# A change to a kernel

A Trainium2 kernel in raw Bass. Each change is traced through the code before it is run; then its result is given, and at the end why.

## The inputs

From the reference program:

~~~python
D_MODEL = 1024
BATCH = 1
SEQ = 256
DEPTH = 2
N_MIXERS = 2
N_LAYERS_A = (DEPTH + 1) // 2
N_LAYERS_B = DEPTH // 2
A_HEADS = 4
A_QK_DIM = D_MODEL // (2 * A_HEADS)
A_V_DIM = D_MODEL // A_HEADS
A_CHUNK = 128
A_HQ = A_HEADS * A_QK_DIM
A_HV = A_HEADS * A_V_DIM
A_IN_COLS = 2 * A_HQ + 2 * A_HV + 2 * A_HEADS
B_HEADS = 8
B_HEAD_DIM = D_MODEL // (2 * B_HEADS)
B_V_DIM = 2 * B_HEAD_DIM
B_ROT_DIM = B_HEAD_DIM // 4
ROPE_THETA = 500000.0
Q_BLOCK = 128
B_IN_COLS = 3 * D_MODEL
N_EXPERTS = 16
N_GROUPS = 4
EXPERTS_PER_GROUP = N_EXPERTS // N_GROUPS
TOP_K = 2
D_EXPERT = 512
MOE_BLOCK = 128
EPS = 1e-6
RW_HEADS = 8
RW_HEAD = 64
RW_DIM = RW_HEADS * RW_HEAD
RW_LORA_W = 64
RW_LORA_A = 64
RW_LORA_G = 128
RW_SPLITS = [RW_DIM, 2 * RW_DIM, 3 * RW_DIM, 3 * RW_DIM + RW_LORA_W,
             3 * RW_DIM + RW_LORA_W + RW_LORA_A]
SG_GROUPS = 4
SG_CHUNK = 128
SG_GROUP_DIM = 128
SG_DIM = SG_GROUPS * SG_GROUP_DIM
AB_IN_DIM = AB_SHIFT_DIM + 2 * SG_DIM
MLA_HEADS = 16
def setup_inputs(seed=0):
    out = dict(first_inputs(seed))
    for name, value in second_inputs(seed + 1).items():
        if name != "x":
            out[name + "_2"] = value
    return out
def setup_inputs(seed=0):
    import zlib
    import numpy as np
    out = dict(_drawn_inputs(seed))
    spreads = {}
    factors = {'a_h_norm': 3.146,
     'b_q_norm': 5.425,
     'b_k_norm': 7.773,
     'b_lam_k1': 2.699,
     'b_lam_k2': 3.351,
     'b_o_norm': 3.678,
     'rw_w2_2': 8.0,
     'rw_a0_2': 2.877,
     'rw_k_k_2': 8.0,
     'rw_k_a_2': 4.887,
     'rw_gn_g_2': 8.0,
     'rw_gn_b_2': 7.707,
     'sg_ln_g_2': 8.0,
     'sg_ln_b_2': 8.0,
     'sg_b_2': 2.749,
     'mla_q_norm_2': 8.0,
     'mla_kv_norm_2': 8.0,
     'moe_b_group_2': 8.0,
     'moe_b_expert_2': 8.0}
    for name, (base, spread) in spreads.items():
        noise = np.random.default_rng([zlib.crc32(name.encode()), seed]).standard_normal(out[name].shape)
        drawn = base * np.exp(spread * noise) if base else spread * noise
        out[name] = jnp.asarray(drawn.astype(out[name].dtype))
    for name, factor in factors.items():
        out[name] = (out[name] * factor).astype(out[name].dtype)
    return out
~~~

## The kernel

This version passes the check below. Parts that the changes do not touch are left out, as marked.

~~~python
from contextlib import ExitStack, contextmanager
import math
import numpy as np
import concourse.bass as bass
from concourse import mybir
F32 = mybir.dt.float32
I32 = mybir.dt.int32
ALU = mybir.AluOpType
ACT = mybir.ActivationFunctionType
AX_X = mybir.AxisListType.X
P = 128
D = 1024
KT = D // P
S = 256
TT = S // P
# ... lines 16 to 27 left out
RC = 32
# ... lines 29 to 76 left out
    names, at, parts = {}, 0, []
# ... lines 78 to 108 left out
def stage(nc, tag, names):
    names = names.split()
    with ExitStack() as held:
        sems = [held.enter_context(nc.semaphore(f"{tag}_{n}", num=STAGE_SEM0 + i)) for i, n in enumerate(names)]
        with nc.Block() as block:
            yield (block, *sems)
        nc.all_engine_barrier(sems_to_clear=range(STAGE_SEM0, STAGE_SEM0 + len(names)))
def linker(eng, sem):
    count = [0]
    def link(ins):
        count[0] += 1
        ins.then_inc(sem, 1)
        eng.wait_ge(sem, count[0])
    return link
def marker(eng, sem):
    count = [0]
    def mark(ins):
        count[0] += 1
        ins.then_inc(sem, 1)
        return count[0]
    def need(mark_no):
        eng.wait_ge(sem, mark_no)
    return mark, need
# ... lines 132 to 136 left out
        def sb(name, shape, dt=F32):
# ... lines 138 to 142 left out
        self.B = [self.big[:, i * BUF:(i + 1) * BUF] for i in range(NBUF)]
        self.PS = ctx.enter_context(nc.psum_tensor("PS", [P, 8, BANK], F32))
# ... lines 145 to 149 left out
        self.act_rows = sb("act_rows", [P, 512])
        self.ada_win = sb("ada_windows", [P, KT, 63])
        self.ada_ones = sb("ada_ones", [P, 63])
        self.ident = sb("ident", [P, P])
        self.ones = sb("ones", [P, P])
        self.ones64 = sb("ones64", [P, P])
# ... lines 156 to 162 left out
        at, _ = VCOL[name]
        return self.vec[:, at + j:at + j + w]
    def const(self, name):
        at, w = self.cnames[name]
        return self.consts[:, at:at + w]
    def row(self, name, j=0, w=None):
        at, ww = RCOL[name]
# ... lines 170 to 172 left out
        _, a, b = self.plan[u].shape
# ... lines 174 to 190 left out
    out, at = [], 0
# ... lines 192 to 197 left out
def project(C, tag, tiles, units, evict, on="act", nb=4, loads=(), late={}, late_evict=None,
            vector=None, vector_end=None, scalar_at={}, tensor_at={}):
# ... lines 200 to 202 left out
    for i, (u, _, _, _) in enumerate(tiles):
# ... lines 204 to 208 left out
        def _(sp):
            for dst, src in loads:
                sp.dma_start(dst, src).then_inc(landed, 16)
            C.refill(sp, u0, units)
            if loads:
                sp.wait_ge(landed, 16 * len(loads))
# ... lines 215 to 248 left out
            def _(act):
                evictions(act)
        else:
            @block.vector
            def _(dve):
                evictions(dve)
        if late or vector:
            @block.vector
            def _(dve):
                link = linker(dve, chain)
                if vector:
                    vector(dve, link, evicted, aside, reply, landed)
                for i in sorted(late):
                    dve.wait_ge(summed, i + 1)
                    late_evict(link, i, C.PS[0:tiles[i][2], i % nb, 0:tiles[i][3]]).then_inc(late_evicted, 1)
                if vector_end:
                    vector_end(dve, link, evicted)
    C.used += units
def cm_tiles(C, u, x, cols=None, m=P, kt=KT, at=0):
# ... lines 268 to 271 left out
def tm_tiles(C, u, x, kt=KT, cols=slice(None)):
# ... lines 273 to 275 left out
def norm(C, tag, src, groups, per, mat, n, eps, sq, out, post=None, affine=None, center=None, floor=None,
         setup=None, loads=(), before=None):
    nc = C.nc
    v = lambda x: x if len(x.shape) == 3 else x.rearrange("p (j t) -> p j t", t=S)
    src, sq = v(src), v(sq)
# ... lines 281 to 292 left out
            def _(sp):
                for dst, s in loads:
                    sp.dma_start(dst, s).then_inc(landed, 16)
                sp.wait_ge(landed, 16 * len(loads))
# ... lines 297 to 375 left out
def modulated_norm(C, tag, gain, shift, scale, loads=(), before=None):
# ... lines 377 to 384 left out
def layer_norm(C, tag, src, g, b, loads=(), before=None):
# ... lines 386 to 392 left out
        def _(act):
            nc.scalar.activation(C.small[:, 8:16], C.v("c", 0, 8), ACT.Silu).then_inc(silu, 1)
        @block.vector
        def _(dve):
            nc.vector.memset(C.ada_ones[:, :], 0.0).then_inc(cleared, 1)
            nc.vector.memset(C.ada_win[:, :, :], 0.0).then_inc(cleared, 1)
            dve.wait_ge(silu, 1)
            dve.wait_ge(cleared, 2)
            nc.vector.memset(C.ada_ones[:, 31:32], 1.0)
            nc.vector.tensor_copy(C.ada_win[:, :, 31:32], C.small[:, 8:16].unsqueeze(2))
def ada_unit(C, pe, at, u, last_u=23):
# ... lines 404 to 415 left out
        last = C.nc.vector.tensor_scalar(acc, w[:, k, :], c, None, ALU.mult) if k == 0 else \
# ... lines 417 to 420 left out
def ada_finish(C, tag, units=0, first=0, n=24):
    nc = C.nc
    u0 = C.used
    rows = C.B[8][:, 512:1024]
# ... lines 425 to 427 left out
            def _(sp):
                C.refill(sp, u0, units)
        @block.scalar
        def _(act):
            act.wait_ge(summed, 1)
            nc.scalar.copy(rows, C.PS[:, ADA_BANK, :]).then_inc(taken, 1)
        @block.tensor
        def _(pe):
            for u in range(units):
                ada_unit(C, pe, u0 + u, first + u, first + units - 1)
            nc.tensor.transpose(C.PS[:, 0, 0:P], C.ident[:, :], C.ident[:, :]).then_inc(summed, 1)
            pe.wait_ge(taken, 1)
            for j in range(4):
                last = nc.tensor.transpose(C.PS[:, 1, j * P:(j + 1) * P], rows[:, j * P:(j + 1) * P], C.ident[:, :])
            last.then_inc(turned, 1)
        @block.vector
        def _(dve):
            link = linker(dve, chain)
            dve.wait_ge(turned, 1)
            got = C.PS[:, 1, :].rearrange("p (j g u) -> p u j g", g=4, u=32)[:, first:first + n]
            m = C.mod[:, 4 * first:4 * (first + n)]
            link(nc.vector.tensor_reduce(m.rearrange("p (u j) -> p u j", j=4), got, AX_X, ALU.add))
            nc.vector.tensor_tensor(m, m, C.v("b_ada", 4 * first, 4 * n), ALU.add)
# ... lines 451 to 459 left out
def attention(C, tag, items, scale, causal, maps, scores, values, combine, buf, mask):
# ... lines 461 to 464 left out
    E = [buf[:, i * W:(i + 1) * W].rearrange("p (m k) -> p m k", m=maps) for i in range(4)]
    at = 4 * W
# ... lines 467 to 473 left out
    bank = lambda i, w0, w1: C.PS[:, first[i % ahead]:first[i % ahead] + maps, w0:w1]
    with stage(nc, tag, "chain scored limit expd probs transposed probs_T pv_done out") as (
# ... lines 476 to 511 left out
        def _(dve):
            mark, need = marker(dve, chain)
            for i in range(n + 2):
                j = i - 2
                if i < n:
                    nk = nks[i]
                    dve.wait_ge(scored, i + 1)
                    if causal:
                        diag = bank(i, (nk - 1) * P, nk * P)
                        masked = mark(nc.vector.tensor_tensor(diag, diag, mask.unsqueeze(1).to_broadcast([P, maps, P]), ALU.add))
# ... lines 522 to 597 left out
    at = [i for i, x in enumerate(ML_UNITS) if x == "w"]
# ... lines 599 to 615 left out
        for n, at in enumerate(fold_at):
# ... lines 617 to 650 left out
        def _(act):
            act.wait_ge(abs_z, 1)
            nc.scalar.activation(tmp, tmp, ACT.Exp, scale=-1.0).then_inc(log1p, 1)
            act.wait_ge(log1p, 1)
            nc.scalar.activation(tmp, tmp, ACT.Ln, bias=1.0).then_inc(log1p, 1)
            act.wait_ge(u_ready, 2)
            nc.scalar.activation(emt, emt, ACT.Exp)
        @block.sync
        def _(sp):
            C.refill(sp, a0, 2)
        @block.tensor
        def _(pe):
            for x in range(2):
                ada_unit(C, pe, a0 + x, 12 + x)
            pe.wait_ge(u_ready, 1)
            for tt in range(TT):
                last = nc.tensor.transpose(C.PS[:, 0, 4 * tt:4 * tt + 4], u[:, tt * P:(tt + 1) * P], C.ident[0:4, 0:4])
            last.then_inc(u_T, 1)
# ... lines 669 to 675 left out
        def _(sp):
            C.refill(sp, a0 + 2, 10)
# ... lines 678 to 735 left out
        def _(act):
            for h in range(4):
                act.wait_ge(clamped, h + 1)
                nc.scalar.activation(Dm[h % 2], Dm[h % 2], ACT.Exp).then_inc(expd, 1)
# ... lines 740 to 755 left out
def diff_attention(C):
# ... lines 757 to 761 left out
    rot, mask, inv = m[:, 0:P], m[:, P:2 * P], m[:, 256:257]
# ... lines 763 to 777 left out
    half = float(np.nextafter(np.float32(math.pi), np.float32(0)))
# ... lines 779 to 808 left out
    with ExitStack() as held:
        squared, square_sum, logged, root, normed, scaled, turned, roped = (
# ... lines 811 to 880 left out
def mla(C):
# ... lines 882 to 890 left out
    rot, mask = m[:, 0:P], m[:, P:2 * P]
# ... lines 892 to 961 left out
def cross_attention(C, tag, src, gain, bias):
# ... lines 963 to 978 left out
    means, squares = C.PS[:, 4, 0:S], C.PS[:, 5, 0:S]
    with ExitStack() as held:
        mean_sum, centered, squared, square_sum, logged, root, scaled, normed = (
# ... lines 982 to 1069 left out
def route(C, tag, M, X, hier):
    nc = C.nc
    E, G = M.E, 4
# ... lines 1073 to 1080 left out
        at = o[0]
# ... lines 1082 to 1084 left out
    tmp, h1, h2, mk, sel, gs = take(E), take(E), take(E), take(E), take(E), take(E)
    pair = take(24)
# ... lines 1087 to 1091 left out
    with stage(nc, tag, "chain logits sig chosen ranks ex") as (block, chain, logits, sig, chosen, ranks, ex):
# ... lines 1093 to 1127 left out
        def _(dve):
# ... lines 1129 to 1144 left out
            gt = gs[:, :, 0:G]
# ... lines 1146 to 1195 left out
    live, before, key, hit, one = (o1(i) for i in range(5))
# ... lines 1197 to 1214 left out
def build_pick(nc, M, e, done):
    for tt in range(TT):
        for x in range(2):
            col = bass.ds(e + x, 1)
# ... lines 1219 to 1230 left out
        last = nc.tensor.transpose(C.PS[0:w, 3, tt * P:(tt + 1) * P], M.pick_w[:, tt, 0:w], C.ident[:, :])
# ... lines 1232 to 1237 left out
def row_product(C, x, ws, bank, col=slice(None), ks=None):
# ... lines 1239 to 1253 left out
        last = nc.tensor.transpose(C.PS[:, bank, f * P:f * P + w], M.act[0:w, f * P:(f + 1) * P], C.ident[0:w, 0:w])
# ... lines 1255 to 1259 left out
        last = nc.tensor.matmul(C.PS[:, bank, j * S:(j + 1) * S], M.yg[0:w, d * P:(d + 1) * P], gT[0:w, :],
                                start=True, stop=True)
# ... lines 1262 to 1266 left out
def experts(C, tag, M, sources, halves):
# ... lines 1268 to 1272 left out
    with stage(nc, tag, names) as (block, picked, gathered, taken, first_done, gate_done, up_done, silu_done, act_ready, act_turned,
                                   actT_ready, down_done, y_taken, scattered, added, gT_moved, chain):
        @block.sync
        def _(sp):
            with sp.Fori(0, pairs - 1) as i:
                for j in range(6):
                    v = u0 + RING + j
                    src = sources[j // 2](2 * i + (2 + j % 2))
                    sp.wait_ge(C.slot_free[v % RING], i + v // RING)
                    sp.dma_start(C.unit(v), src).then_inc(C.slot_loaded[v % RING], 16)
            C.refill(sp, u0 + 6 * (pairs - 1), 6)
# ... lines 1284 to 1325 left out
        def _(act):
            act.wait_ge(gathered, 1)
            take_gathered(C, M, P, taken)
            with act.Fori(0, pairs) as p:
# ... lines 1330 to 1341 left out
                for half in range(2):
                    act.wait_ge(down_done, 2 * p + (half + 1))
                    if half:
                        for j in range(4, 6):
                            act.sem_inc(C.freed(u0 + j), 1)
                    nc.scalar.copy(M.yg[:, half * 512:(half + 1) * 512], C.PS[:, 5 + half, :]).then_inc(y_taken, 1)
        @block.vector
        def _(dve):
            build_pick(nc, M, 0, picked)
            nc.vector.memset(M.gT, 0.0).then_inc(y_taken, 1)
            nc.vector.memset(M.yg, 0.0).then_inc(y_taken, 1)
            nc.vector.memset(M.yacc, 0.0).then_inc(added, 1)
            list_left(C, M, linker(dve, chain))
            with dve.Fori(0, pairs) as p:
# ... lines 1356 to 1359 left out
                for j in range(2, 4):
                    dve.sem_inc(C.freed(u0 + j), 1)
# ... lines 1362 to 1370 left out
def experts_left(C, tag, M, loads, gate, up):
    nc = C.nc
    names = "gate_in up_in down_in picked gathered taken gate_done silu_done act_ready act_turned actT_ready down_done y_taken scattered added"
    with stage(nc, tag, names) as (block, gate_in, up_in, down_in, picked, gathered, taken, gate_done, silu_done, act_ready, act_turned,
# ... lines 1375 to 1383 left out
        def _(sp):
            def body(n):
                e = entry(sp, 1, n, M.E - 1)
                parts = [(dst, src(e)) for dst, src in loads]
                sp.wait_ge(down_done, n + 1)
                for (dst, src), loaded in zip(parts, (gate_in, up_in, down_in)):
                    sp.dma_start(dst, src).then_inc(loaded, 16)
            blocks(sp, body)
        @block.tensor
        def _(pe):
            pe.sem_inc(down_done, 1)
            def body(n):
# ... lines 1396 to 1398 left out
                pe.wait_ge(taken, n + 1)
# ... lines 1400 to 1408 left out
                row_product(C, M.actT, [M.ow_down], 6, slice(512, 1024)).then_inc(down_done, 1)
                pe.wait_ge(y_taken, n + 1)
# ... lines 1411 to 1415 left out
        def _(act):
            def body(n):
# ... lines 1418 to 1425 left out
                nc.scalar.copy(M.yg[0:64, :], C.PS[0:64, 5:7, :].rearrange("p b n -> p (b n)")).then_inc(y_taken, 1)
            blocks(act, body)
        @block.vector
        def _(dve):
            dve.sem_inc(added, 1)
            def body(n):
                e, first = entry(dve, 1, n, M.E - 1), entry(dve, 9, n, S - 64)
                for tt in range(TT):
                    col = bass.ds(e, 1)
# ... lines 1435 to 1452 left out
def moe1(C, tag, l):
# ... lines 1454 to 1457 left out
    src = (lambda e: gu[e, :, 0:4, :], lambda e: gu[e, :, 4:8, :], lambda e: dn[e])
# ... lines 1459 to 1466 left out
def moe2(C, tag, l):
# ... lines 1468 to 1471 left out
    src = (lambda e: g[e], lambda e: u[e], lambda e: d[e])
# ... lines 1473 to 1479 left out
def mixer_ab_loads(C):
    t = C.t
    W, w2, g2 = C.B[3], C.B[9][:, 0:512], C.B[9][:, 512:1024]
    Hf = C.H[:, :, :].rearrange("p j t -> p (j t)")
# ... lines 1484 to 1489 left out
def mixer_ab(C, close):
    nc = C.nc
    B = C.B
    half = lambda b, i: tiles3(b, 4 * i, 4)
# ... lines 1494 to 1570 left out
    A, G = half(B[3], 0), half(B[3], 1)
# ... lines 1572 to 1581 left out
    KK, BV = half(B[5], 0), half(B[5], 1)
    K2, E = half(B[6], 0), half(B[6], 1)
    At, Bt, Kt, Rt = half(B[7], 0), half(B[7], 1), half(B[8], 0), half(B[8], 1)
    RN = half(B[8], 1)
    BON = A
    flat = lambda x: x.rearrange("p j t -> p (j t)")
    PC = C.small[:, 32:64].rearrange("p (j c) -> p j c", j=4)
    def decays(dve, link, evicted, aside, reply, landed):
# ... lines 1590 to 1592 left out
        link(nc.vector.memset(flat(E).rearrange("p (n c) -> p n c", c=RC)[:, :, 0:1], 0.0))
        dve.wait_ge(evicted, 4)
        link(nc.vector.tensor_scalar(LW, LW, -math.exp(-0.5), None, ALU.mult))
        link(nc.vector.tensor_tensor_scan(flat(CS), flat(E), flat(LW), 0.0, ALU.mult, ALU.add))
        nc.vector.tensor_tensor(LW, CS, LW, ALU.subtract)
        dve.wait_ge(evicted, 8)
        for j in range(4):
            last = nc.vector.tensor_scalar(K2[:, j, :], A[:, j, :], 1.0, C.v("rw_k_a_2", j), ALU.subtract, ALU.mult)
        link(last)
        link(nc.vector.scalar_tensor_tensor(K2, K2, 1.0, k, ALU.add, ALU.mult))
        for j in range(4):
            nc.vector.scalar_tensor_tensor(E[:, j, :], r[:, j, :], C.v("rw_r_k_2", j), K2[:, j, :], ALU.mult, ALU.mult)
    project(C, "rw_lora", tiles, 0, evict, vector=decays)
    def post(link, b):
        w = slice(2 * b, 2 * b + 2)
# ... lines 1608 to 1613 stand in the diff
        @block.tensor
        def _(pe):
            for j in range(4):
# ... lines 1617 to 1623 stand in the diff
                    for j in range(4):
                        last = nc.tensor.transpose(C.PS[:, 2 + 2 * n + tt, j * P:(j + 1) * P],
                                                   src[:, j, tt * P:(tt + 1) * P], C.ident[:, :])
                last.then_inc(turned, 1)
        @block.scalar
        def _(act):
            nc.scalar.activation(Bt, CS, ACT.Exp, scale=-1.0).then_inc(expd, 1)
            nc.scalar.activation(Rt, CS, ACT.Exp).then_inc(expd, 1)
            nc.scalar.activation(At, LW, ACT.Exp).then_inc(expd, 1)
            act.wait_ge(expd, 3)
            for n, dst in enumerate((Vtok, Btok, Ktok)):
                act.wait_ge(turned, n + 1)
                nc.scalar.copy(dst, C.PS[:, 2 + 2 * n:4 + 2 * n, :])
        @block.vector
        def _(dve):
# ... lines 1639 to 1650 stand in the diff
    OT, NT = m8(B[1][:, 0:1024]), m8(B[1][:, 1024:2048])
    X0 = m8(B[9][:, 0:1024])
# ... lines 1653 to 1839 stand in the diff
        link(last)
    def post(link, b):
        w = slice(2 * b, 2 * b + 2)
        for j in range(2 * b, 2 * b + 2):
            last = nc.vector.scalar_tensor_tensor(YI[:, j, :], YI[:, j, :], C.v("rw_gn_g_2", j), RN[:, j, :], ALU.mult, ALU.mult)
        link(last)
        link(nc.vector.tensor_tensor(YI[:, w, :], YI[:, w, :], BON[:, w, :], ALU.add))
        nc.vector.tensor_tensor(MIX[:, w, :], YI[:, w, :], G[:, w, :], ALU.mult)
    norm(C, "rw_gn", YT, 4, 1, C.ones64[:, :], 64, GN_EPS_COL, B[7][:, 0:1024], RN, post, center=YI, setup=setup)
    T = tiles3(B[0])
    project(C, "ab_out", cm_tiles(C, 0, MIX) + cm_tiles(C, 1, MIX), 2, add_alpha(C, T), on="dve",
            loads=cross_attention_loads(C))
    return T
def weight_plan(t):
# ... lines 1854 to 1878 left out
def two_blocks(nc, t, cnames, out):
    with ExitStack() as ctx:
        C = Chip(nc, t, ctx, cnames)
        C.plan = weight_plan(t)
        with stage(nc, "start", "landed") as (block, landed):
            @block.sync
            def _(sp):
                small = [(C.vec[:, :], t["vec"]), (C.ident[:, :], C.const("ident")), (C.ones[:, :], C.const("ones")),
                         (C.ones64[:, :], C.const("ones64")), (C.X[:, :, :], t["x_T"])] + mlstm_loads(C)
                for dst, src in small:
                    sp.dma_start(dst, src).then_inc(landed, 16)
                for v in range(RING):
                    C.load(sp, v)
                sp.wait_ge(landed, 16 * len(small))
            @block.vector
            def _(dve):
                for col, value in ((EPS_COL, EPS), (LN_EPS_COL, LN_EPS), (GN_EPS_COL, GN_EPS), (ONE_COL, 1.0)):
                    nc.vector.memset(C.small[:, col:col + 1], value)
# ... lines 1897 to 1916 left out
            def _(sp):
                sp.dma_start(out, C.X[:, :, :]).then_inc(stored, 16)
                sp.wait_ge(stored, 16)
def column(a):
    return np.ascontiguousarray(np.asarray(a, np.float32).reshape(-1, P).T)
def lay_out(x):
# ... lines 1923 to 1934 left out
    rows = []
# ... lines 1936 to 1971 left out
~~~

## The check

Each version is built for the chip and then run in the instruction-level simulator with its race detector on. The run must end, and the outputs must be finite and agree with the reference within bounds. A version can fail by a data race, a semaphore race, a deadlock, NaN or inf, wrong values, a read of memory that it has not written, or a refusal by the build. The simulator fills memory that was never written with NaN and refuses most reads of bytes that still belong to an earlier tile.

## Change 1, to the kernel above

~~~diff
--- before.py
+++ after.py
@@ -1608,6 +1608,9 @@
         link(nc.vector.tensor_tensor(KK[:, w, :], KK[:, w, :], RN[:, w, :], ALU.mult))
         nc.vector.tensor_tensor(BV[:, w, :], KK[:, w, :], A[:, w, :], ALU.mult)
     norm(C, "rw_kkn", KK, 4, 1, C.ones64[:, :], 1, None, At, RN, post, floor=1e-12)
+    Bs, Ks = BV, K2
+    by_chunk = lambda x: x.rearrange("p j (c u) -> p j c u", u=RC)
+    to_end = PC.unsqueeze(3).to_broadcast([P, 4, S // RC, RC])
     Btok, Ktok = (B[4][:, i * 1024:(i + 1) * 1024].rearrange("p (t c) -> p t c", t=TT) for i in range(2))
     Htok, Vtok = (B[2][:, i * 1024:(i + 1) * 1024].rearrange("p (t c) -> p t c", t=TT) for i in range(2))
     with stage(nc, "rw_scale", "chain expd bonus made turned") as (block, chain, expd, bonus, made, turned):
@@ -1617,7 +1620,7 @@
                 last = nc.tensor.matmul(C.PS[:, j // 2, (j % 2) * S:(j % 2 + 1) * S], C.ones64[:, :], E[:, j, :],
                                         start=True, stop=True)
             last.then_inc(bonus, 1)
-            for n, src in enumerate((v, Bt, Kt)):
+            for n, src in enumerate((v, Bs, Ks)):
                 if n:
                     pe.wait_ge(made, n)
                 for tt in range(TT):
@@ -1639,12 +1642,15 @@
             link = linker(dve, chain)
             dve.wait_ge(expd, 1)
             link(nc.vector.tensor_tensor(Kt, K2, Bt, ALU.mult))
-            nc.vector.tensor_tensor(Bt, BV, Bt, ALU.mult).then_inc(made, 2)
+            link(nc.vector.tensor_tensor(Bt, BV, Bt, ALU.mult))
+            dve.wait_ge(expd, 2)
+            link(nc.vector.tensor_copy(PC, by_chunk(Rt)[:, :, :, RC - 1]))
+            nc.vector.tensor_tensor(by_chunk(Bs), by_chunk(Bt), to_end, ALU.mult).then_inc(made, 1)
+            nc.vector.tensor_tensor(by_chunk(Ks), by_chunk(Kt), to_end, ALU.mult).then_inc(made, 1)
             dve.wait_ge(bonus, 1)
             nc.vector.tensor_tensor(BON, C.PS[:, 0:2, :].rearrange("p b (h t) -> p (b h) t", t=S), v, ALU.mult)
+            nc.vector.tensor_tensor(Rt, r, Rt, ALU.mult)
             dve.wait_ge(expd, 3)
-            link(nc.vector.tensor_copy(PC, flat(Rt).rearrange("p (j c u) -> p j c u", j=4, u=RC)[:, :, :, RC - 1]))
-            nc.vector.tensor_tensor(Rt, r, Rt, ALU.mult)
             nc.vector.scalar_tensor_tensor(At, At, -1.0, KK, ALU.mult, ALU.mult)
     m8 = lambda x: x.rearrange("p (h c) -> p h c", c=P)
     UM, UT = m8(B[0][:, 0:1024]), m8(B[0][:, 1024:2048])
@@ -1653,187 +1659,279 @@
     Hf = C.H[:, :, :].rearrange("p j t -> p (j t)")
     WT = m8(Hf[:, 0:1024])
     masks = [Hf[:, 1024 + i * P:1024 + (i + 1) * P] for i in range(5)]
-    m_d, m_dT, m_oT, m_ltT, m_leT = (x.unsqueeze(1).to_broadcast([P, 8, P]) for x in masks)
-    ident8 = C.ident[:, :].unsqueeze(1).to_broadcast([P, 8, P])
+    m_d, m_dT, m_oT, m_ltT, m_leT = (x.unsqueeze(1).to_broadcast([P, 4, P]) for x in masks)
+    ident4 = C.ident[:, :].unsqueeze(1).to_broadcast([P, 4, P])
     MB, MK = (b.rearrange("p (t h c) -> p t h c", t=TT, h=8) for b in (B[5], B[6]))
-    GT = At
+    Gtok = [C.act_rows[:, :], B[9][:, 0:512]]
     Y, Zs = UM, UT
-    def bank8(b):
-        return C.PS[:, b:b + 2, :].rearrange("p b (h c) -> p (b h) c", c=P)
-    for tb in range(TT):
-        tc = slice(tb * P, (tb + 1) * P)
-        rows = [(slice(64 * (i // 4), 64 * (i // 4) + 64), i % 4) for i in range(8)]
-        hcol = [slice(P * (i % 4) + 64 * (i // 4), P * (i % 4) + 64 * (i // 4) + 64) for i in range(8)]
-        def products(pe, bank, lhs, rhs):
-            for i, (rw, pair) in enumerate(rows):
-                last = nc.tensor.matmul(bank8(bank)[:, i, :], lhs[rw, pair, tc], rhs[rw, pair, tc], start=True, stop=True)
-            return last
-        def each(bank, lhs, rhs):
-            for i in range(8):
-                last = nc.tensor.matmul(bank8(bank)[:, i, 0:rhs.shape[2]], lhs[:, i, :], rhs[:, i, :], start=True, stop=True)
-            return last
-        with stage(nc, f"rw_mat{tb}", "chain product masked turned") as (block, chain, product, masked, turned):
-            @block.tensor
-            def _(pe):
-                products(pe, 0, Bt, At).then_inc(product, 1)
-                products(pe, 2, At, Bt).then_inc(product, 1)
-                products(pe, 4, Kt, At).then_inc(product, 1)
-                products(pe, 6, Bt, Rt).then_inc(product, 1)
-                pe.wait_ge(masked, 1)
-                products(pe, 0, Kt, Rt).then_inc(product, 1)
-                pe.wait_ge(masked, 2)
-                for j in range(4):
-                    last = nc.tensor.transpose(C.PS[:, 2, j * P:(j + 1) * P], At[:, j, tc], C.ident[:, :])
-                last.then_inc(turned, 1)
-                pe.wait_ge(masked, 3)
-                for i in range(8):
-                    last = nc.tensor.matmul(C.PS[:, 4, i * 64:(i + 1) * 64], NT[:, i, :], Vtok[:, tb, hcol[i]], start=True, stop=True)
-                last.then_inc(turned, 1)
-            @block.vector
-            def _(dve):
-                link = linker(dve, chain)
-                dve.wait_ge(product, 1)
-                link(nc.vector.tensor_tensor(UT, bank8(0), m_dT, ALU.mult))
-                link(nc.vector.tensor_tensor(OT, bank8(0), m_oT, ALU.mult))
-                dve.sem_inc(masked, 1)
-                dve.wait_ge(product, 2)
-                link(nc.vector.tensor_tensor(UM, bank8(2), m_d, ALU.mult))
-                dve.sem_inc(masked, 1)
-                dve.wait_ge(product, 3)
-                link(nc.vector.tensor_tensor(NT, bank8(4), m_ltT, ALU.mult))
-                dve.sem_inc(masked, 1)
-                link(nc.vector.tensor_tensor(WT, UT, ident8, ALU.add))
-                dve.wait_ge(product, 5)
-                link(nc.vector.tensor_tensor(MB[:, tb, :, :], bank8(6), m_leT, ALU.mult))
-                link(nc.vector.tensor_tensor(MK[:, tb, :, :], bank8(0), m_leT, ALU.mult))
-            @block.scalar
-            def _(act):
-                act.wait_ge(turned, 1)
-                for hh in range(2):
-                    nc.scalar.copy(X0[:, 4 * hh:4 * hh + 4, 0:64],
-                                   C.PS[:, 2, :].rearrange("p (j c) -> p j c", c=P)[:, :, 64 * hh:64 * hh + 64])
-                act.wait_ge(turned, 2)
-                nc.scalar.copy(X0[:, :, 64:128], C.PS[:, 4, :].rearrange("p (i c) -> p i c", c=64))
-        with stage(nc, f"rw_inv{tb}", "chain squared grown taken taken_T applied solved gturned") as (
-                block, chain, squared, grown, taken, taken_T, applied, solved, gturned):
-            @block.tensor
-            def _(pe):
-                for n in range(3):
-                    if n:
-                        pe.wait_ge(taken_T, n)
-                    last = each(0, UT, UM)
-                    if n < 2:
-                        last = each(2, UM, UT)
-                    last.then_inc(squared, 1)
-                    pe.wait_ge(taken, n + 1)
-                    if n:
-                        pe.wait_ge(grown, n)
-                    each(4, UM, WT).then_inc(applied, 1)
-                pe.wait_ge(grown, 3)
-                each(0, WT, X0).then_inc(applied, 1)
-                pe.wait_ge(solved, 2)
-                each(2, OT, Y).then_inc(applied, 1)
-                pe.wait_ge(solved, 4)
-                each(4, WT, Zs).then_inc(applied, 1)
-                pe.wait_ge(solved, 5)
-                gt = X0.rearrange("p h c -> p (h c)")
-                for j in range(4):
-                    last = nc.tensor.transpose(C.PS[:, 6, j * P:(j + 1) * P], gt[:, j * P:(j + 1) * P], C.ident[:, :])
-                last.then_inc(gturned, 1)
-            @block.scalar
-            def _(act):
-                for n in range(3):
-                    act.wait_ge(squared, n + 1)
-                    if n:
-                        act.wait_ge(applied, n)
-                    nc.scalar.copy(UM, bank8(0)).then_inc(taken, 1)
-                for n, (dst, b) in enumerate(((Y, 0), (Zs, 2))):
-                    act.wait_ge(applied, 4 + n)
-                    nc.scalar.copy(dst[:, 0:4, :], bank8(b)[:, 0:4, :]).then_inc(solved, 1)
-                act.wait_ge(gturned, 1)
-                nc.scalar.copy(GT[:, :, tc], C.PS[:, 6, :].rearrange("p (j c) -> p j c", c=P))
-            @block.vector
-            def _(dve):
-                link = linker(dve, chain)
-                for n in range(3):
-                    if n < 2:
-                        dve.wait_ge(squared, n + 1)
-                        if n:
-                            dve.wait_ge(applied, n)
-                        nc.vector.tensor_copy(UT, bank8(2)).then_inc(taken_T, 1)
-                    dve.wait_ge(applied, n + 1)
-                    link(nc.vector.tensor_tensor(WT, WT, bank8(4), ALU.add))
-                    dve.sem_inc(grown, 1)
-                for n, (dst, b) in enumerate(((Y, 0), (Zs, 2))):
-                    dve.wait_ge(applied, 4 + n)
-                    nc.vector.tensor_copy(dst[:, 4:8, :], bank8(b)[:, 4:8, :]).then_inc(solved, 1)
-                dve.wait_ge(applied, 6)
-                g = X0.rearrange("p h c -> p (h c)")[:, 0:512].rearrange("p (j x c) -> p x j c", x=2, c=64)
-                hh = Htok[:, tb, :].rearrange("p (j x c) -> p x j c", x=2, c=64)
-                for x in range(2):
-                    ys, ps = Y[:, 4 * x:4 * x + 4, :], bank8(4)[:, 4 * x:4 * x + 4, :]
-                    link(nc.vector.tensor_tensor(g[:, x], ys[:, :, 0:64], ps[:, :, 0:64], ALU.add))
-                    link(nc.vector.tensor_tensor(hh[:, x], ys[:, :, 64:128], ps[:, :, 64:128], ALU.add))
-                dve.sem_inc(solved, 1)
-    ST = B[0][:, 0:512].rearrange("p (j c) -> p j c", c=P)
-    TMP = B[0][:, 512:1024].rearrange("p (j c) -> p j c", c=P)
-    DEC = B[0][:, 1024:1536].rearrange("p (j c) -> p j c", c=P)
-    YT, YI = half(B[1], 0), half(B[1], 1)
-    bd = C.ones64[:, :].unsqueeze(1).to_broadcast([P, 4, P])
-    ps4 = lambda b, rw=slice(0, P): C.PS[rw, b, :].rearrange("p (j c) -> p j c", c=P)
-    with stage(nc, "rw_seq", "chain state read sa update shown intra") as (block, chain, state, read, sa, update, shown, intra):
+    NC = S // RC
+    PCc = PC.rearrange("p j c -> p c j")
+    hcol = [slice(P * (i % 4) + 64 * (i // 4), P * (i % 4) + 64 * (i // 4) + 64) for i in range(8)]
+    rows = [(slice(64 * (i // 4), 64 * (i // 4) + 64), i % 4) for i in range(8)]
+    hs = [slice(0, 4), slice(4, 8)]
+    def bank(b):
+        return C.PS[:, b, :].rearrange("p (h c) -> p h c", c=P)
+    names = ("chain product ut um ot w_begun nt mb mk squared taken applied grown turned x0_ready solved_a solved_d finished")
+    with stage(nc, "rw_tri", names) as (block, chain, product, ut, um, ot, w_begun, nt, mb, mk, squared, taken, applied, grown,
+                                        turned, x0_ready, solved_a, solved_d, finished):
+        bk = lambda tb, b: (b - 2 * tb) % 8
         @block.tensor
         def _(pe):
-            for c in range(S // RC):
-                tb, at = divmod(c * RC, P)
-                rw = slice(at, at + RC)
-                col = slice(c * RC, (c + 1) * RC)
-                pe.wait_ge(state, c + 1)
+            def products(tb, b, lhs, rhs):
+                tc = slice(tb * P, (tb + 1) * P)
                 for j in range(4):
-                    last = nc.tensor.matmul(ps4(0, rw)[:, j, :], GT[:, j, col], ST[:, j, :], start=True, stop=True)
-                last.then_inc(read, 1)
+                    for g in range(2):
+                        rw, pair = rows[4 * g + j]
+                        last = nc.tensor.matmul(bank(bk(tb, b) + g)[:, j, :], lhs[rw, pair, tc], rhs[rw, pair, tc],
+                                                start=True, stop=True)
+                        if j == 3:
+                            last.then_inc(product, 1)
+            def each(tb, b, g, lhs, rhs):
                 for j in range(4):
-                    jc = slice(j * P, (j + 1) * P)
-                    nc.tensor.matmul(ps4(1)[:, j, :], Ktok[rw, tb, jc], Vtok[rw, tb, jc], start=(j == 0), stop=False)
-                pe.wait_ge(sa, c + 1)
+                    last = nc.tensor.matmul(bank(bk(tb, b) + g)[:, j, :], lhs[:, 4 * g + j, :], rhs[:, 4 * g + j, :],
+                                            start=True, stop=True)
+                return last
+            def squares(tb, n):
+                for g in range(2):
+                    if n == 0:
+                        pe.wait_ge(ut, 2 * tb + g + 1)
+                        pe.wait_ge(um, 2 * tb + g + 1)
+                    else:
+                        pe.wait_ge(taken, 10 * tb + 4 * n - 2 + 2 * g)
+                    if n < 2:
+                        last = each(tb, 2, g, UM, UT)
+                    if n == 0:
+                        pe.wait_ge(ot, 2 * tb + g + 1)
+                    each(tb, 0, g, UT, UM).then_inc(squared, 1)
+            def applications(tb, n):
+                for g in range(2):
+                    pe.wait_ge(taken, 10 * tb + (9 + g if n == 2 else 4 * n + 1 + 2 * g))
+                    if n == 0:
+                        pe.wait_ge(nt, 2 * tb + g + 1)
+                        pe.wait_ge(w_begun, 2 * tb + g + 1)
+                    else:
+                        pe.wait_ge(grown, 6 * tb + 2 * n - 1 + g)
+                    each(tb, 4, g, UM, WT).then_inc(applied, 1)
+            def core(tb):
+                squares(tb, 0)
+                applications(tb, 0)
+                squares(tb, 1)
+                pe.wait_ge(mb, 2 * tb + 2)
+                products(tb, 6, Kt, Rt)
+                applications(tb, 1)
+                squares(tb, 2)
+                pe.wait_ge(mk, 2 * tb + 2)
                 for j in range(4):
-                    jc = slice(j * P, (j + 1) * P)
-                    last = nc.tensor.matmul(ps4(1)[:, j, :], Btok[rw, tb, jc], Htok[rw, tb, jc], start=False, stop=(j == 3))
-                last.then_inc(update, 1)
-                for j in range(4):
-                    last = nc.tensor.matmul(C.PS[:, 2 + j // 2, (j % 2) * S + c * RC:(j % 2) * S + (c + 1) * RC],
-                                            ST[:, j, :], Rt[:, j, col], start=True, stop=True)
-                last.then_inc(shown, 1)
-            for tb in range(TT):
+                    last = nc.tensor.transpose(C.PS[:, bk(tb, 6), j * P:(j + 1) * P], At[:, j, tb * P:(tb + 1) * P], C.ident[:, :])
+                last.then_inc(turned, 1)
                 for i in range(8):
-                    o = C.PS[64 * (i // 4):64 * (i // 4) + 64, 4 + (i % 4) // 2, ((i % 4) % 2) * S + tb * P:((i % 4) % 2) * S + (tb + 1) * P]
-                    hc = slice(P * (i % 4) + 64 * (i // 4), P * (i % 4) + 64 * (i // 4) + 64)
-                    nc.tensor.matmul(o, Htok[:, tb, hc], MB[:, tb, i, :], start=True, stop=False)
-                    last = nc.tensor.matmul(o, Vtok[:, tb, hc], MK[:, tb, i, :], start=False, stop=True)
-            last.then_inc(intra, 1)
+                    last = nc.tensor.matmul(C.PS[:, bk(tb, 6) + 1, i * 64:(i + 1) * 64], NT[:, i, :], Vtok[:, tb, hcol[i]],
+                                            start=True, stop=True)
+                last.then_inc(turned, 1)
+                applications(tb, 2)
+                pe.wait_ge(x0_ready, 3 * tb + 3)
+                for g in range(2):
+                    pe.wait_ge(grown, 6 * tb + 5 + g)
+                    each(tb, 0, g, WT, X0).then_inc(applied, 1)
+            def across(tb):
+                for g in range(2):
+                    pe.wait_ge((solved_a, solved_d)[g], 2 * tb + 1)
+                    each(tb, 2, g, OT, Y).then_inc(applied, 1)
+            def back(tb):
+                for g in range(2):
+                    pe.wait_ge((solved_a, solved_d)[g], 2 * tb + 2)
+                    each(tb, 4, g, WT, Zs).then_inc(applied, 1)
+            products(0, 0, Bt, At)
+            products(0, 2, At, Bt)
+            products(0, 4, Kt, At)
+            products(0, 6, Bt, Rt)
+            core(0)
+            products(1, 0, Bt, At)
+            across(0)
+            products(1, 2, At, Bt)
+            back(0)
+            products(1, 4, Kt, At)
+            pe.wait_ge(finished, 2)
+            products(1, 6, Bt, Rt)
+            core(1)
+            across(1)
+            back(1)
         @block.vector
         def _(dve):
-            link = linker(dve, chain)
-            link(nc.vector.memset(ST, 0.0))
-            dve.sem_inc(state, 1)
-            for c in range(S // RC):
-                tb, at = divmod(c * RC, P)
-                rw = slice(at, at + RC)
-                dve.wait_ge(read, c + 1)
-                link(nc.vector.tensor_tensor(Htok[rw, tb, :], Htok[rw, tb, :], C.PS[rw, 0, :], ALU.add))
-                dve.sem_inc(sa, 1)
-                decay = PC[:, :, c:c + 1].to_broadcast([P, 4, P])
-                nc.vector.tensor_tensor(TMP, ST, decay, ALU.mult)
-                link(nc.vector.tensor_tensor(DEC, bd, decay, ALU.mult))
-                dve.wait_ge(update, c + 1)
-                link(nc.vector.tensor_tensor(DEC, ps4(1), DEC, ALU.mult))
-                dve.wait_ge(shown, c + 1)
-                link(nc.vector.tensor_tensor(ST, TMP, DEC, ALU.add))
-                dve.sem_inc(state, 1)
-            dve.wait_ge(intra, 1)
-            t4 = lambda b: C.PS[:, b:b + 2, :].rearrange("p b (h t) -> p (b h) t", t=S)
-            link(nc.vector.tensor_copy(YT, t4(4)))
-            link(nc.vector.tensor_tensor(YT, YT, t4(2), ALU.add))
+            mark, need = marker(dve, chain)
+            for tb in range(TT):
+                def masked(src, b, g, mask, dst, done):
+                    dve.wait_ge(product, 10 * tb + b + g + 1)
+                    nc.vector.tensor_tensor(dst, bank(bk(tb, min(b, 6)) + g), mask, ALU.mult).then_inc(done, 1)
+                def grow(n):
+                    for g in range(2):
+                        dve.wait_ge(applied, 12 * tb + 2 * n + g + 1)
+                        nc.vector.tensor_tensor(WT[:, hs[g], :], WT[:, hs[g], :], bank(bk(tb, 4) + g), ALU.add).then_inc(grown, 1)
+                for g in range(2):
+                    masked(Bt, 0, g, m_dT, UT[:, hs[g], :], ut)
+                    masked(At, 2, g, m_d, UM[:, hs[g], :], um)
+                    masked(Bt, 0, g, m_oT, OT[:, hs[g], :], ot)
+                for g in range(2):
+                    masked(Kt, 4, g, m_ltT, NT[:, hs[g], :], nt)
+                for g in range(2):
+                    masked(Bt, 6, g, m_leT, MB[:, tb, hs[g], :], mb)
+                grow(0)
+                for g in range(2):
+                    masked(Kt, 8, g, m_leT, MK[:, tb, hs[g], :], mk)
+                grow(1)
+                grow(2)
+                for n, (dst, b) in enumerate(((Y, 0), (Zs, 2))):
+                    dve.wait_ge(applied, 12 * tb + 8 + 2 * n)
+                    nc.vector.tensor_copy(dst[:, hs[1], :], bank(bk(tb, b) + 1)).then_inc(solved_d, 1)
+                gt = Gtok[tb].rearrange("p (j x c) -> p x j c", x=2, c=64)
+                ht = Htok[:, tb, :].rearrange("p (j x c) -> p x j c", x=2, c=64)
+                for g in range(2):
+                    dve.wait_ge(applied, 12 * tb + 11 + g)
+                    if g == 0:
+                        dve.wait_ge(solved_a, 2 * tb + 2)
+                    ys, ps = Y[:, hs[g], :], bank(bk(tb, 4) + g)
+                    nc.vector.tensor_tensor(gt[:, g], ys[:, :, 0:64], ps[:, :, 0:64], ALU.add)
+                    last = mark(nc.vector.tensor_tensor(ht[:, g], ys[:, :, 64:128], ps[:, :, 64:128], ALU.add))
+                    need(last)
+                    dve.sem_inc(finished, 1)
+        @block.gpsimd
+        def _(pool):
+            for tb in range(TT):
+                for g in range(2):
+                    pool.wait_ge(ut, 2 * tb + g + 1)
+                    nc.gpsimd.tensor_tensor(WT[:, hs[g], :], UT[:, hs[g], :], ident4, ALU.add).then_inc(w_begun, 1)
+        @block.scalar
+        def _(act):
+            for tb in range(TT):
+                for n in range(3):
+                    for g in range(2):
+                        act.wait_ge(squared, 6 * tb + 2 * n + g + 1)
+                        nc.scalar.copy(UM[:, hs[g], :], bank(bk(tb, 0) + g)).then_inc(taken, 1)
+                        if n == 0:
+                            act.wait_ge(w_begun, 2 * tb + g + 1)
+                        if n < 2:
+                            nc.scalar.copy(UT[:, hs[g], :], bank(bk(tb, 2) + g)).then_inc(taken, 1)
+                act.wait_ge(turned, 2 * tb + 1)
+                for g in range(2):
+                    nc.scalar.copy(X0[:, hs[g], 0:64], bank(bk(tb, 6))[:, :, 64 * g:64 * g + 64]).then_inc(x0_ready, 1)
+                act.wait_ge(turned, 2 * tb + 2)
+                nc.scalar.copy(X0[:, :, 64:128], C.PS[:, bk(tb, 6) + 1, :].rearrange("p (i c) -> p i c", c=64)).then_inc(x0_ready, 1)
+                for n, (dst, b) in enumerate(((Y, 0), (Zs, 2))):
+                    act.wait_ge(applied, 12 * tb + 7 + 2 * n)
+                    nc.scalar.copy(dst[:, hs[0], :], bank(bk(tb, b))).then_inc(solved_a, 1)
+    MT = B[0].rearrange("p (t q j k) -> p t q j k", t=TT, q=4, j=4)
+    US = B[1].rearrange("p (t q j v) -> p t q j v", t=TT, q=4, j=4)
+    DG = B[7].rearrange("p (c j k) -> p c j k", c=NC, j=4)
+    DGt = B[7].rearrange("p (t q j k) -> p t q j k", t=TT, q=4, j=4)
+    unit = Hf[:, 0:64]
+    YT, YI = half(B[8], 0), half(B[1], 1)
+    half_rows = [slice(0, 64), slice(64, 128)]
+    names = "chain united diagonal added_u made_m u_taken m_taken extra r_ready stepped state shown y_taken"
+    with stage(nc, "rw_seq", names) as (block, chain, united, diagonal, added_u, made_m, u_taken, m_taken, extra, r_ready, stepped,
+                                        state, shown, y_taken):
+        @block.tensor
+        def _(pe):
+            for src, dst in ((Ktok, Vtok), (Btok, Htok)):
+                for tb in range(TT):
+                    for j in range(4):
+                        for x in range(2):
+                            hc = hcol[4 * x + j]
+                            for q in range(4):
+                                rw = slice(RC * q, RC * (q + 1))
+                                last = nc.tensor.matmul(C.PS[half_rows[x], 4 + q, tb * S + j * 64:tb * S + (j + 1) * 64],
+                                                        src[rw, tb, hc], dst[rw, tb, hc],
+                                                        start=(src is Ktok and tb == 0 and j == 0), stop=(src is Btok and tb == 1 and j == 3))
+            last.then_inc(added_u, 1)
+            for tb in range(TT):
+                for j in range(4):
+                    for x in range(2):
+                        hc = hcol[4 * x + j]
+                        for q in range(4):
+                            rw = slice(RC * q, RC * (q + 1))
+                            last = nc.tensor.matmul(C.PS[half_rows[x], q, tb * S + j * 64:tb * S + (j + 1) * 64],
+                                                    Gtok[tb][rw, hc], Btok[rw, tb, hc], start=True, stop=True)
+            last.then_inc(made_m, 1)
+            pe.wait_ge(u_taken, 4)
+            for tb in range(TT):
+                for j in range(4):
+                    for x in range(2):
+                        last = nc.tensor.matmul(C.PS[half_rows[x], 6 + j // 2, (j % 2) * S + tb * P:(j % 2) * S + (tb + 1) * P],
+                                                Gtok[tb][:, hcol[4 * x + j]], MB[:, tb, 4 * x + j, :], start=True, stop=True)
+            last.then_inc(extra, 1)
+            pe.wait_ge(m_taken, 4)
+            def within(tb, j):
+                for src, m in ((Htok, MB), (Vtok, MK)):
+                    for x in range(2):
+                        nc.tensor.matmul(C.PS[half_rows[x], 2 * x + j // 2, (j % 2) * S + tb * P:(j % 2) * S + (tb + 1) * P],
+                                         src[:, tb, hcol[4 * x + j]], m[:, tb, 4 * x + j, :],
+                                         start=(src is Htok and tb == 0 and j % 2 == 0), stop=False)
+            def show(c):
+                t, q = divmod(c - 1, 4)
+                for j in range(4):
+                    for x in range(2):
+                        at = (j % 2) * S + c * RC
+                        last = nc.tensor.matmul(C.PS[half_rows[x], 2 * x + j // 2, at:at + RC], US[half_rows[x], t, q, j, :],
+                                                Rt[half_rows[x], j, c * RC:(c + 1) * RC],
+                                                start=False, stop=(c == NC - 1 and j % 2 == 1))
+                return last
+            for c in range(1, NC - 1):
+                t, q = divmod(c, 4)
+                t0, q0 = divmod(c - 1, 4)
+                for x in range(2):
+                    if c > 1:
+                        pe.wait_ge(state, 2 * (c - 1) - 1 + x)
+                    for j in range(4):
+                        last = nc.tensor.matmul(C.PS[half_rows[x], 4 + x, (c % 2) * S + j * 64:(c % 2) * S + (j + 1) * 64],
+                                                MT[half_rows[x], t, q, j, :], US[half_rows[x], t0, q0, j, :], start=True, stop=True)
+                    last.then_inc(stepped, 1)
+                if c <= 4:
+                    for j in range(2):
+                        within((c - 1) // 2, 2 * ((c - 1) % 2) + j)
+                else:
+                    if c == 5:
+                        pe.wait_ge(r_ready, 2)
+                    for d in range(3):
+                        show(3 * (c - 5) + d + 1) if 3 * (c - 5) + d + 1 < c else None
+            pe.wait_ge(state, 2 * (NC - 2))
+            for c in range(6, NC):
+                last = show(c)
+            last.then_inc(shown, 1)
+        @block.scalar
+        def _(act):
+            act.wait_ge(added_u, 1)
+            for q in range(4):
+                nc.scalar.copy(US[:, :, q, :, :], C.PS[:, 4 + q, :].rearrange("p (t j v) -> p t j v", t=TT, j=4)).then_inc(u_taken, 1)
+            act.wait_ge(shown, 1)
+            nc.scalar.copy(YT[64:128, :, :], C.PS[64:128, 2:4, :].rearrange("p b (j t) -> p (b j) t", t=S))
+        @block.gpsimd
+        def _(pool):
+            nc.gpsimd.tensor_tensor(unit, C.ident[:, 0:64], C.ident[:, 64:128], ALU.add).then_inc(united, 1)
+            pool.wait_ge(united, 1)
+            nc.gpsimd.tensor_tensor(DG, unit.unsqueeze(1).unsqueeze(1).to_broadcast([P, NC, 4, 64]),
+                                    PCc.unsqueeze(3).to_broadcast([P, NC, 4, 64]), ALU.mult).then_inc(diagonal, 1)
+        @block.vector
+        def _(dve):
+            dve.wait_ge(diagonal, 1)
+            dve.wait_ge(made_m, 1)
+            for q in (1, 2, 3, 0):
+                nc.vector.tensor_tensor(MT[:, :, q, :, :], C.PS[:, q, :].rearrange("p (t j k) -> p t j k", t=TT, j=4),
+                                        DGt[:, :, q, :, :], ALU.add).then_inc(m_taken, 1)
+            dve.wait_ge(u_taken, 4)
+            for c in range(1, NC - 1):
+                t, q = divmod(c, 4)
+                for x in range(2):
+                    dve.wait_ge(stepped, 2 * (c - 1) + x + 1)
+                    s = US[half_rows[x], t, q, :, :]
+                    nc.vector.tensor_tensor(s, s, C.PS[half_rows[x], 4 + x, (c % 2) * S:(c % 2 + 1) * S].rearrange(
+                        "p (j v) -> p j v", v=64), ALU.add).then_inc(state, 1)
+                if c == 1:
+                    dve.wait_ge(extra, 1)
+                if c <= 2:
+                    b = c - 1
+                    nc.vector.tensor_tensor(Rt[:, 2 * b:2 * b + 2, :], Rt[:, 2 * b:2 * b + 2, :],
+                                            C.PS[:, 6 + b, :].rearrange("p (j t) -> p j t", t=S), ALU.add).then_inc(r_ready, 1)
+            dve.wait_ge(shown, 1)
+            nc.vector.tensor_copy(YT[0:64, :, :], C.PS[0:64, 0:2, :].rearrange("p b (j t) -> p (b j) t", t=S))
     def setup(link):
         for j in range(4):
             last = nc.vector.tensor_scalar(BON[:, j, :], BON[:, j, :], C.v("rw_gn_b_2", j), None, ALU.add)
~~~

### Trace

1. Hunks in order.
   - 1608: names `Bs, Ks = BV, K2` and broadcasts `PC` as `to_end` [P,4,8,32].
   - 1617: the transposes take `Bs`, `Ks`.
   - 1639: the vector part of rw_scale now fills PC, Bs, Ks and two single `made` increments.
   - 1653: rw_mat/rw_inv become one stage rw_tri (18 semaphores, banks rotated by `bk`). rw_seq is rewritten (13 semaphores, banks 0-7, MT in B[0], US in B[1], DG in B[7], `unit` in C.H, Gtok in act_rows and B[9]).

2. rw_scale. Does a Vector read meet an unfinished Vector write? `Kt` and `Bt` are linked, `dve.wait_ge(expd, 2)` covers Rt, and the PC copy is linked before `to_end` is read. Bs overwrites BV after the linked Bt product has read it; Ks overwrites K2 after the linked Kt product. PE waits `made` 1 for Bs and 2 for Ks, one increment each. `Rt = r*Rt` follows the linked PC read. Closed.

3. Bank map: tb=0 gives 0,2,4,6; tb=1 gives 6,0,2,4 (each +g). `products` writes row tile g to bank +g. The Trainium skill warns about two row tiles in one bank; here they use separate banks. Product counts are 1,2 / 3,4 / 5,6 / 7,8, then 9,10 from core; `masked` waits 10*tb+b+g+1, and b=8 gives 9,10 with bank `min(b,6)`. They match.

4. First trip of core(0). squares(0), g=0, waits ut 1 and um 1, then writes bank 2, already read for UM. It waits ot 1 before writing bank 0, whose two mask reads are then over. ACT at squared 1 copies UM (taken 1), waits w_begun 1, and copies UT (taken 2); g=1 gives 3,4. The gpsimd read of UT is thus over before UT is replaced. n=1 gives taken 5-8; n=2 gives 9,10. squares waits 2,4 then 6,8; applications waits 1,3 / 5,7 / 9,10. All agree.
   Could ACT overwrite UM while applications(0) reads it? ACT waits for squared 3, raised after applications(0) in PE order, and the skill says matmuls complete in program order. Closed.

5. WT. Pool writes it after ut; applications(0) waits w_begun and nt; grow(n) waits applied 2n+g+1; the next application waits grown 1,2 then 3,4. Vector's read-back of its own WT therefore passes through PE's wait on grown. At tb=1 Pool needs ut 3, which Vector issues after applied 12, when back(0) has read WT. Closed.

6. Deadlock in core? Vector order is masks, MB, grow(0), MK, grow(1), grow(2). PE order is applications(0), squares(1), wait mb 2, second products, applications(1), squares(2), wait mk 2. grow(0) needs only applications(0); MK needs products 9,10, issued after mb 2. ACT finishes n=2 at squared 5,6, before the transposes and `turned`. No cycle appears.

7. Tail of tb=0. Applied counts: X0 solve 7,8, across 9,10, back 11,12. ACT waits 7,9; Vector waits 8,10, then 11,12. Bank 6 goes At transposes, X0 copy (x0_ready 3), then products(1,0). Banks 0,1 are rewritten by products(1,2) after across waited solved_a 1 and solved_d 1. Banks 2,3 are rewritten after back waited solved 2. Banks 4,5 wait `finished` 2, raised after Vector read both. Vector's read of its own Y[hs1] follows applied 12, reached only through PE's wait on solved_d. Closed.

8. Does Gtok[1] = B[9][:, 0:512] clobber X0? X0 heads 0-3 share those bytes. Their last read at tb=1 is applied 19,20; Gtok[1] is written after applied 23. Gtok[0] is act_rows [P,512] fp32, written before use. At is no longer overwritten, so tb=1 transposes the original.

9. rw_seq, U. Bank 4+q takes row tile q only, partitions 64x, columns tb*256+j*64, to 512. `start` falls on Ktok, tb 0, j 0 for each x and q; the skill says that clears the bank over the quadrants written, so later matmuls overwrite first and the Btok pass adds. made_m likewise keeps row tile q in bank q, with no accumulation. K=32 rows at 96 were already used by the old chunk loop.

10. MT. `unit` is two identity halves, linked by `united`; DG is diag(PC) per chunk, and its Pool operands lie in SBUF. Its PC operand needs three free dims, which fits a 3-D pattern. Vector waits diagonal and made_m. MT holds G^T·Bs plus the diagonal, used as lhsT, giving P·S + Bs^T(G·S); U adds Ks^T·V + Bs^T·H. This equals the old recurrence, with the decay now inside Bs and Ks.

11. Recurrence. c=1 uses US[0,0], the state after a zero start. PE at c=2, x=0 waits state 1, x=1 waits 2; Vector increments two per chunk. Bank 4+x is thus read before rewriting. c=6 waits state 9,10; final wait is 12. u_taken 4 precedes Vector's in-place adds and PE's use of banks 6,7.

12. Output. within covers (0,0-1), (0,2-3), (1,0-1), (1,2-3) at c=1..4, starting banks 0 and 2, then 1 and 3, once each, after m_taken 4. show runs 1,2,3 at c=5, then 4,5 at c=6, then 6,7 at the end. show(3) needs state 2, and PE has passed state 8. The last trips need index 6 at state 12. Chunk 0 needs only within. Rt gets G·MB before r_ready 2. In `show`, each bank keeps row tile x. Evacuations use disjoint partitions and banks after `shown`.

13. Reuse: B[0], B[1], B[7] and Kt are dead by rw_seq; YT on Kt and YI on US are used in norm after the stage barrier. Unpacking counts are 18 and 13. STAGE_SEM0 is not printed; 18 names is only a little above experts' 16.

14. Every traced wait closes, each semaphore has one producing engine, and the algebra agrees. The riskiest new access is Gtok[1] over X0, closed by `dve.wait_ge(applied, 12 * tb + 11 + g)`. Residual doubt lies in the 32-row by 64-column tiles and the semaphore count. The forecast is a pass.

Verdict before the run: it passes the check (chance of passing: 82 in 100).

### Result

The version passed the check. It also gave the right result on a Trainium2 chip.

## Why change 1 passed

A near version failed with a semaphore race:

~~~text
SemaphoreRace: Activation (I-6015) increments semaphore 215:rw_tri_solved from 2 to 3 and is not ordered after PE (I-5691)'s wait for it >= 2, which can be met by DVE (I-5911) (incremented it to 2) and also by this update: on hardware the wait may pass after either.
~~~

From that version to this one (the hunks that bear on the fault; 3 others are left out):

~~~diff
--- before.py
+++ after.py
@@ -1672,7 +1672,7 @@
     def bank(b):
         return C.PS[:, b, :].rearrange("p (h c) -> p h c", c=P)
-    names = ("chain product ut um ot w_begun nt mb mk squared taken applied grown turned x0_ready solved finished")
+    names = ("chain product ut um ot w_begun nt mb mk squared taken applied grown turned x0_ready solved_a solved_d finished")
     with stage(nc, "rw_tri", names) as (block, chain, product, ut, um, ot, w_begun, nt, mb, mk, squared, taken, applied, grown,
-                                        turned, x0_ready, solved, finished):
+                                        turned, x0_ready, solved_a, solved_d, finished):
         bk = lambda tb, b: (b - 2 * tb) % 8
         @block.tensor
@@ -1736,9 +1736,9 @@
             def across(tb):
                 for g in range(2):
-                    pe.wait_ge(solved, 4 * tb + 1 + g)
+                    pe.wait_ge((solved_a, solved_d)[g], 2 * tb + 1)
                     each(tb, 2, g, OT, Y).then_inc(applied, 1)
             def back(tb):
                 for g in range(2):
-                    pe.wait_ge(solved, 4 * tb + 3 + g)
+                    pe.wait_ge((solved_a, solved_d)[g], 2 * tb + 2)
                     each(tb, 4, g, WT, Zs).then_inc(applied, 1)
             products(0, 0, Bt, At)
@@ -1783,10 +1783,11 @@
                 for n, (dst, b) in enumerate(((Y, 0), (Zs, 2))):
                     dve.wait_ge(applied, 12 * tb + 8 + 2 * n)
-                    dve.wait_ge(solved, 4 * tb + 2 * n + 1)
-                    nc.vector.tensor_copy(dst[:, hs[1], :], bank(bk(tb, b) + 1)).then_inc(solved, 1)
+                    nc.vector.tensor_copy(dst[:, hs[1], :], bank(bk(tb, b) + 1)).then_inc(solved_d, 1)
                 gt = Gtok[tb].rearrange("p (j x c) -> p x j c", x=2, c=64)
                 ht = Htok[:, tb, :].rearrange("p (j x c) -> p x j c", x=2, c=64)
                 for g in range(2):
                     dve.wait_ge(applied, 12 * tb + 11 + g)
+                    if g == 0:
+                        dve.wait_ge(solved_a, 2 * tb + 2)
                     ys, ps = Y[:, hs[g], :], bank(bk(tb, 4) + g)
                     nc.vector.tensor_tensor(gt[:, g], ys[:, :, 0:64], ps[:, :, 0:64], ALU.add)
@@ -1818,5 +1819,5 @@
                 for n, (dst, b) in enumerate(((Y, 0), (Zs, 2))):
                     act.wait_ge(applied, 12 * tb + 7 + 2 * n)
-                    nc.scalar.copy(dst[:, hs[0], :], bank(bk(tb, b))).then_inc(solved, 1)
+                    nc.scalar.copy(dst[:, hs[0], :], bank(bk(tb, b))).then_inc(solved_a, 1)
     MT = B[0].rearrange("p (t q j k) -> p t q j k", t=TT, q=4, j=4)
     US = B[1].rearrange("p (t q j v) -> p t q j v", t=TT, q=4, j=4)
~~~

The version holds because each solve signal has one producer. Across block 0, PE must see the upper half of `Y`, copied by Vector, before `each(tb, 2, g, OT, Y)` at g=1. It waits through `pe.wait_ge((solved_a, solved_d)[g], 2 * tb + 1)`. `solved_d` rises only with Vector's copies and `solved_a` only with ScalarE's, each counted from one queue.

In the near version one `solved` served both engines. PE waited for 2 at g=1. Vector's `Y` copy normally made that 2. But the g=0 product raises `applied` to 9, which frees ScalarE's `Zs` copy with its own increment, and nothing made that copy wait for Vector's. ScalarE could thus bring the count to 2 while Vector's half of `Y` was unwritten, and PE would read old bytes. The message names this: PE's wait for >= 2, DVE's increment to 2, Activation's 2 to 3. Vector's wait on `solved` ordered Vector after ScalarE, not the reverse. The deciding rule, that a wait must not be satisfiable by an increment that it did not count and that is ordered neither after the wait nor after the increments it counted, comes from the message; the count arithmetic comes from the code. The printed result also reports a right result on a chip.

The trace in hindsight. The forecast was right. Step 7 recounted the split waits and step 14 supplied the general fact: "each semaphore has one producing engine". Yet step 14 ranked Gtok[1] over X0 as riskiest, a sound order, rather than the solve handshake. Step 8 is slightly off there: `each(tb, 0, g, WT, X0)` reads heads 0-3 only at g=0, so their last read at tb=1 is applied 19, and 20 belongs to heads 4-7. Both come before 23, so its conclusion stands.

Step 12 is false in "show(3) needs state 2": it reads `US[0,2]`, whose two halves raise `state` to 3 and 4, so the value is 4. PE has passed 8 by c=5, so the conclusion stands.

Step 13 rested partly on left-out lines, `STAGE_SEM0` among them. The pass settles the doubts about semaphore space and the 32-row by 64-column tiles.

To carry over. When two engines each finish half of a result, check whether the other engine's next increment can meet a consumer's wait on a shared semaphore before the intended half is written.
